# A change to a kernel

A Trainium2 kernel in raw Bass for eight cores. Each change is traced through the code before it is run; then its result is given, and at the end why.

## The inputs

From the reference program:

~~~python
D_MODEL = 1024
BATCH = 1
SEQ = 512
DEPTH = 2
N_MIXERS = 2
N_LAYERS_A = (DEPTH + N_MIXERS - 1) // N_MIXERS
N_LAYERS_B = DEPTH // N_MIXERS
D_FF = 2816
FFN_RESIDUAL_SCALE = 0.5
N_SUBLAYER_NORMS = 6
SGU_DIM = 2 * D_MODEL
SGU_GROUPS = 8
SGU_GROUP_DIM = SGU_DIM // SGU_GROUPS
CHUNK = 128
CONV_DIM = D_MODEL
CONV_WIDTH = 31
EPS = 1e-6
kernel_name = "hybrid_sgu_conformer_conv_macaron"
_drawn_inputs = setup_inputs
def setup_inputs(seed: int = 0) -> dict:
    key = jax.random.key(seed)
    ks = jax.random.split(key, 18)
    f32 = jnp.float32
    nrm = lambda k, shape, scale: (jax.random.normal(k, shape, f32) * scale).astype(f32)
    x = jax.random.normal(ks[0], (BATCH, SEQ, D_MODEL), f32)
    norm_g = 1.0 + nrm(ks[1], (DEPTH, N_SUBLAYER_NORMS, D_MODEL), 0.05)
    ff_w_gate = nrm(ks[2], (DEPTH, 2, D_MODEL, D_FF), D_MODEL ** -0.5)
    ff_w_up = nrm(ks[3], (DEPTH, 2, D_MODEL, D_FF), D_MODEL ** -0.5)
    ff_w_down = nrm(ks[4], (DEPTH, 2, D_FF, D_MODEL), D_FF ** -0.5)
    sgu_w_in = nrm(ks[5], (N_LAYERS_A, D_MODEL, 2 * SGU_DIM), D_MODEL ** -0.5)
    sgu_ln_g = 1.0 + nrm(ks[6], (N_LAYERS_A, SGU_DIM), 0.05)
    sgu_ln_b = nrm(ks[7], (N_LAYERS_A, SGU_DIM), 0.02)
    sgu_w_spatial = nrm(ks[8], (N_LAYERS_A, SGU_GROUPS, CHUNK, CHUNK), CHUNK ** -0.5)
    sgu_b_spatial = 1.0 + nrm(ks[9], (N_LAYERS_A, SGU_GROUPS, CHUNK), 0.1)
    sgu_w_out = nrm(ks[10], (N_LAYERS_A, SGU_DIM, D_MODEL), SGU_DIM ** -0.5)
    conv_w_pw1 = nrm(ks[11], (N_LAYERS_B, D_MODEL, 2 * CONV_DIM), D_MODEL ** -0.5)
    conv_w_dw = nrm(ks[12], (N_LAYERS_B, CONV_WIDTH, CONV_DIM), CONV_WIDTH ** -0.5)
    conv_b_dw = nrm(ks[13], (N_LAYERS_B, CONV_DIM), 0.02)
    conv_ln_g = 1.0 + nrm(ks[14], (N_LAYERS_B, CONV_DIM), 0.05)
    conv_ln_b = nrm(ks[15], (N_LAYERS_B, CONV_DIM), 0.02)
    conv_w_pw2 = nrm(ks[16], (N_LAYERS_B, CONV_DIM, D_MODEL), CONV_DIM ** -0.5)
    return {
        "x": x, "norm_g": norm_g,
        "ff_w_gate": ff_w_gate, "ff_w_up": ff_w_up, "ff_w_down": ff_w_down,
        "sgu_w_in": sgu_w_in, "sgu_ln_g": sgu_ln_g, "sgu_ln_b": sgu_ln_b,
        "sgu_w_spatial": sgu_w_spatial, "sgu_b_spatial": sgu_b_spatial, "sgu_w_out": sgu_w_out,
        "conv_w_pw1": conv_w_pw1, "conv_w_dw": conv_w_dw, "conv_b_dw": conv_b_dw,
        "conv_ln_g": conv_ln_g, "conv_ln_b": conv_ln_b, "conv_w_pw2": conv_w_pw2,
    }
def setup_inputs(seed=0):
    import zlib
    import numpy as np
    out = dict(_drawn_inputs(seed))
    spreads = {}
    factors = {'sgu_ln_b': 6.467, 'conv_ln_b': 5.229}
    for name, (base, spread) in spreads.items():
        noise = np.random.default_rng([zlib.crc32(name.encode()), seed]).standard_normal(out[name].shape)
        drawn = base * np.exp(spread * noise) if base else spread * noise
        out[name] = __import__('jax').numpy.asarray(drawn.astype(out[name].dtype))
    for name, factor in factors.items():
        out[name] = (out[name] * factor).astype(out[name].dtype)
    return out
~~~

## The kernel

This version passes the check below. Parts that the changes do not touch are left out, as marked.

~~~python
from contextlib import ExitStack
import numpy as np
import concourse.bass as bass
from concourse import mybir
F32 = mybir.dt.float32
F32R = mybir.dt.float32r
ACT = mybir.ActivationFunctionType
ALU = mybir.AluOpType
P = 128
CORES = 8
SEQ = 512
D_MODEL = 1024
KT = D_MODEL // P
# ... lines 14 to 17 left out
GROUPS = 8
GD = SGU_DIM // GROUPS
CHUNK = 128
TAPS = 31
EPS = 1e-6
N_NORMS = 12
OWN = SEQ // CORES
BEFORE = 32
MID = BEFORE + OWN
SLOTS = 192
BAND = 32
STRIPS = P // BAND
M, L = (0, 1, 2), (1, 2)
X = (4, 5)
XS = slice(BAND * X[0], BAND * (X[-1] + 1))
WIDE = 512
SLABS = 4
PIECE = SLABS * WIDE
HALF = WIDE // 2
Y_WIDE = D_MODEL // STRIPS
# ... lines 38 to 40 left out
QUARTER = HALF // STRIPS
TAIL = TAIL_STEPS * QUARTER
KIND, SUPERS, OUT_BANDS, OUT_CHUNKS, PRE, POST = range(6)
SUBS = [("ffn", [(n, X) for n in FFN_SUPERS], X, (3, 4, 4), 0, 1),
# ... lines 45 to 68 left out
        at = slot_of(piece)
# ... lines 70 to 95 left out
def bands_of(phase):
    if phase[0] == "in":
        return SUBS[phase[1]][SUPERS][phase[2]][1]
    return M if phase[0] == "mix" else SUBS[phase[1]][OUT_BANDS]
# ... lines 100 to 110 left out
PRE_UNITS = [["w", *X], ["w", *X, *M]] + [list(sub[SUPERS][0][1]) for sub in SUBS[2:]]
def pairs(units):
    return [tuple(units[n:n + 2]) for n in range(0, len(units), 2)]
def turn_pairs(q, n):
    steps, bands = SUBS[q][SUPERS][n]
    return (pairs([("w", s) for s in steps]) if q == 0 else []) + pairs(bands)
def turns():
    found = []
    for q, sub in enumerate(SUBS):
        found.append(("stat", q))
        if sub[KIND] == "ffn":
            found += [("turn", q, n, pair) for n in range(len(sub[SUPERS])) for pair in turn_pairs(q, n)]
            found += [("rows",)] if q == 0 else []
        elif sub[KIND] == "sgu":
            found += [("moment", 0), ("moment", 1)] + [("turn", q, 1, (band,)) for band in M]
        else:
            found += [("turn", q, 0, pair) for pair in pairs(M)] + [("taps",), ("channels", 0), ("channels", 1)]
# ... lines 128 to 142 stand in the diff
O_DW_B = O_NORM + N_NORMS * KT
O_CLN_G = O_DW_B + KT
O_CLN_B = O_CLN_G + KT
O_DW = O_CLN_B + KT
N_PARAM = O_DW + KT * TAPS
class Signal:
    def __init__(self, sem, events):
        self.sem, self.events = sem, list(events)
        self.count = {e: i + 1 for i, e in enumerate(self.events)}
        self.raised = 0
    def at(self, event):
        return self.sem, self.count[event]
    def now(self, event):
        assert self.events[self.raised] == event, (self.events[self.raised], event)
        self.raised += 1
        return self.sem
def build_trunk(nc, x_in, params, spatial, causal, sgu_gain_shift, sgu_bias, weights, out):
    with ExitStack() as ctx:
# ... lines 161 to 165 left out
        def sb(name, shape, dt=F32, at=None):
            n = 4 * int(np.prod(shape[1:]))
            return nc.alloc_sbuf_tensor_at(name, shape, dt, offset=region(n) if at is None else at)
        x_fm = sb("x_fm", [P, KT, SLOTS])
        xs = sb("xs", [P, KT, SLOTS])
        sq = sb("sq", [P, KT, SLOTS])
        add_x = sb("add_x", [P, KT, BAND])
        parts_at = region(4 * 2 * KT * P)
        x_hi = sb("x_hi", [P, KT, P], F32R, at=parts_at)
        x_lo = sb("x_lo", [P, KT, P], F32R, at=parts_at + 4 * KT * P)
# ... lines 176 to 182 stand in the diff
        h_fm = sb("h_fm", [P, FT, MID], at=mid_at)
        v = sb("v", [P, STRIPS, WIDE], at=mid_at)
        v_x = sb("v_x", [P, len(X), WIDE], at=mid_at + 4 * STRIPS * WIDE)
        u = sb("u", [P, 3, WIDE], at=mid_at + 4 * 6 * WIDE)
        gated = sb("gated", [P, 3, WIDE], at=mid_at + 4 * 9 * WIDE)
        g_fm = sb("g_fm", [P, ST, MID], at=mid_at + 4 * 12 * WIDE)
        conv_in = sb("conv_in", [P, KT, MID], at=mid_at)
        conv_y = sb("conv_y", [P, KT, OWN], at=mid_at + 4 * KT * MID)
        conv_sq = sb("conv_sq", [P, KT, OWN], at=mid_at + 4 * KT * (MID + OWN))
        z_fm = sb("z_fm", [P, KT, OWN], at=mid_at + 4 * KT * (MID + 2 * OWN))
        taps_at = mid_at + 4 * KT * (MID + 3 * OWN)
# ... lines 194 to 199 stand in the diff
        h_at = region(4 * 6 * HALF)
        h = sb("h", [P, 6, HALF], at=h_at)
        y = sb("y", [P, 3, Y_WIDE], at=h_at)
        y_w = sb("y_w", [P, D_MODEL], at=h_at + 4 * 2 * Y_WIDE)
        w_mix = sb("w_mix", [P, GROUPS, MID])
        mask = sb("mask", [P, MID])
        w_mix_x = sb("w_mix_x", [P, STRIPS, len(X), 2, BAND])
        w_spatial_x = sb("w_spatial_x", [P, len(X), 2, BAND])
        mask_x = sb("mask_x", [P, len(X), BAND])
# ... lines 209 to 216 left out
        ones = sb("ones", [P, P])
        same_token = sb("same_token", [P, BAND])
        par = sb("par", [P, N_PARAM])
        eps = sb("eps", [P, 1])
# ... lines 221 to 245 left out
        bank = [ctx.enter_context(nc.psum_tensor(f"bank{i}", [P, WIDE], F32)) for i in range(8)]
        gains = par[:, O_NORM:O_DW_B].rearrange("p (n k) -> p n k", k=KT)
        dw_b = par[:, O_DW_B:O_CLN_G].rearrange("p (k o) -> p k o", o=1)
        cln_g, cln_b = par[:, O_CLN_G:O_CLN_B], par[:, O_CLN_B:O_DW]
        dw = par[:, O_DW:N_PARAM].rearrange("p (k j) -> p k j", j=TAPS)
        def col(c):
            return slice(c, c + 1)
        def strip(g):
            return slice(BAND * g, BAND * (g + 1))
        def tokens(band, n=1):
            return slice(BAND * band, BAND * (band + n))
        def gain_row(row):
            return gains[:, row, :].rearrange("p (k o) -> p k o", o=1).broadcast_to([P, KT, BAND])
# ... lines 259 to 264 left out
        def turn_bank(use):
            return bank[TURN_BANKS[TURNS.index(use) % 2]]
# ... lines 267 to 270 left out
        def turns_of(q, n):
            return [use for use in TURNS if use[0:3] == ("turn", q, n)]
        def out_operand(q, kt, band):
            if q == 1:
                return g_fm[:, kt, tokens(band)]
            if q == 4:
                return z_fm[:, kt, tokens(band - 1)]
            return h_x[:, kt, tokens(band - X[0])] if q == 0 else h_fm[:, kt, tokens(band)]
        def sem(name):
            return ctx.enter_context(nc.semaphore(name))
        is_kind = lambda q, kind: SUBS[q][KIND] == kind
# ... lines 282 to 287 left out
        const_ready = Signal(sem("const_ready"), ["eps", "four_eps", "ones", "zero", "ident", "w_mix_x"])
        masked = Signal(sem("masked"), ["whole"] + [(g, n) for g in range(STRIPS) for n in range(len(X))])
        squared = Signal(sem("squared"), [(0, w) for w in (0, 1, "four", "two", "one")]
                         + [(q, unit, w) for q in range(1, len(SUBS)) for unit in (["w"] if q == 1 else []) + list(SUBS[q - 1][OUT_BANDS])
                            for w in ("eight", "four", "two", "one")])
        hi_done = Signal(sem("hi_done"), [(p, j) for p in FIRST_PIECES for j in range(SLABS)] + SPLIT[len(FIRST_PIECES):])
        x_hi_done = Signal(sem("x_hi_done"), [(q, k) for q in range(2) for k in range(KT)])
        h_hi_done = Signal(sem("h_hi_done"), [t for t in TURNS if t[0:2] == ("turn", 0) and t[3] != X])
# ... lines 296 to 307 stand in the diff
        xs_first = Signal(sem("xs_first"), range(KT))
        h_lo_done = Signal(sem("h_lo_done"), h_hi_done.events)
        w_step = Signal(sem("w_step"), [("stats", 0), ("stats", 1), "mv", "ms", "inv"] + [("x", k) for k in range(KT)] + ["xs"])
        rows_kept = Signal(sem("rows_kept"), ["rows"])
        made = Signal(sem("made"), [e for e in in_units if not is_kind(e[0][1], "sgu")])
        pre_scaled = Signal(sem("pre_scaled"), range(len(SUBS)))
        y_step = Signal(sem("y_step"), [(q, band, w) for q, band in out_bands for w in ("stats", "mv", "ms")])
        post_scaled = Signal(sem("post_scaled"), out_bands)
        x_step = Signal(sem("x_step"), [(q, band, w) for q, band in out_bands
                                        for w in ("gain", "x") + (("xs",) if q < LAST else ())])
        v_step = Signal(sem("v_step"), [("stats", s) for s in range(STRIPS)] + ["mv"] + [(band, w) for band in X for w in ("stats", "mv")]
                        + ["inv"] + [("norm", s) for s in range(STRIPS)] + ["mean", "off", "square", "var", "x_inv"]
                        + [(band, "norm") for band in X])
        shifted = Signal(sem("shifted"), [(band, n) for band in M for n in range(2)])
        u_step = Signal(sem("u_step"), [(band, w) for band in M for w in ("gain", "shift")])
# ... lines 323 to 333 stand in the diff
        y_turned = Signal(sem("y_turned"), out_bands)
        tap_added = Signal(sem("tap_added"), SUM_ORDER)
        def raw(piece):
            return w_raw[:, slot_of(piece)]
        def raw_quarters(q, half, j, g):
            slot = slot_of(("in", q, FFN_SUPERS[-1][0], half))
# ... lines 340 to 344 left out
        def gate_or_up(phase, band, o):
            if not is_tail(phase) or band not in bands_of(phase):
                return sums(phase, band)[:, o * HALF:(o + 1) * HALF]
            return sums(phase, band)[:, 0:2 * TAIL].rearrange("p (s o c) -> p s o c", s=TAIL_STEPS, o=2)[:, :, o, :]
        def gated_part(of, phase, band):
            if not is_tail(phase) or band not in bands_of(phase):
                return of
            return of[:, 0:TAIL].rearrange("p (s c) -> p s c", s=TAIL_STEPS)
# ... lines 353 to 364 left out
        def emptied(phase, band):
# ... lines 366 to 373 left out
            return func_done.at((phase, band)) if is_kind(phase[1], "sgu") else made.at((phase, band))
        def turn_emptied(use):
            if use[0] == "stat":
                return rooted.at(("pre", use[1]))
            if use[0] == "moment":
                return rooted.at(("vx",)) if use[1] else v_step.at("mean")
            if use[0] == "rows":
                return rows_kept.at("rows")
# ... lines 382 to 390 stand in the diff
        def _(sp):
            for n, piece in enumerate(PIECES):
                if n < 2:
                    tiles = slice(n * SLABS, (n + 1) * SLABS)
                    sp.dma_start(x_fm[:, tiles, :], x_in[:, tiles, :]).then_inc(x_loaded[n], 16)
                before = SLOT_USERS[piece][0]
# ... lines 397 to 401 left out
                if n == SGU_TABLES_AFTER:
                    sp.dma_start(w_mix[:], spatial[:, 0]).then_inc(sgu_loaded, 16)
                    sp.dma_start(mask[:], causal[:, 0]).then_inc(sgu_loaded, 16)
                    for g in range(STRIPS):
                        for i, b in enumerate(X):
                            rows = strip(b % STRIPS)
                            sp.dma_start(w_spatial_x[strip(g), i], spatial[rows, 1, 2 * g:2 * g + 2, 0:BAND]).then_inc(sgu_loaded, 16)
                            sp.dma_start(mask_x[strip(g), i], causal[rows, 1, 0:BAND]).then_inc(sgu_loaded, 16)
                        for b in M:
                            sp.dma_start(s_bias[strip(g), b], sgu_bias[strip(b), 2 * g:2 * g + 2]).then_inc(sgu_loaded, 16)
                        columns = slice(g * WIDE, (g + 1) * WIDE)
                        sp.dma_start(sgu_gain[strip(g)], sgu_gain_shift[0, columns].partition_broadcast(BAND)).then_inc(sgu_loaded, 16)
                        sp.dma_start(sgu_shift[strip(g)], sgu_gain_shift[1, columns].partition_broadcast(BAND)).then_inc(sgu_loaded, 16)
            for band in L:
                sp.wait_ge(*x_step.at((LAST, band, "x")))
                sp.dma_start(out[:, :, tokens(band - 1)], x_fm[:, :, tokens(band)]).then_inc(out_stored, 16)
            sp.wait_ge(out_stored, 16 * len(L))
        SGU_DMAS = 2 + STRIPS * (2 * len(X) + len(M) + 2)
        @block.gpsimd
        def _(pool):
            pool.memset(eps[:], EPS).then_inc(const_ready.now("eps"), 1)
            pool.memset(four_eps[:], 4 * EPS).then_inc(const_ready.now("four_eps"), 1)
            pool.memset(ones[:], 1.0).then_inc(const_ready.now("ones"), 1)
# ... lines 425 to 429 left out
            def squares_first():
                for n in range(2):
                    tiles = slice(n * SLABS, (n + 1) * SLABS)
# ... lines 433 to 435 left out
                    pool.tensor_tensor(sq[:, tiles], x_fm[:, tiles], x_fm[:, tiles], ALU.mult).then_inc(squared.now((0, n)), 1)
                for n, before, word in ((4, 1, "four"), (2, "four", "two"), (1, "two", "one")):
                    pool.wait_ge(*squared.at((0, before)))
                    pool.tensor_tensor(sq[:, 0:n], sq[:, 0:n], sq[:, n:2 * n], ALU.add).then_inc(squared.now((0, word)), 1)
            def squares(q, unit):
                at = slice(0, P) if unit == "w" else tokens(unit)
                pool.wait_ge(*(x_lo_done.at((1, KT - 1)) if unit == "w" else x_step.at((q - 1, unit, "x"))))
                pool.wait_ge(*turn_done.at(("stat", q - 1)))
                pool.tensor_tensor(sq[:, :, at], x_fm[:, :, at], x_fm[:, :, at], ALU.mult).then_inc(squared.now((q, unit, "eight")), 1)
                for n, before, word in ((4, "eight", "four"), (2, "four", "two"), (1, "two", "one")):
                    pool.wait_ge(*squared.at((q, unit, before)))
                    pool.tensor_tensor(sq[:, 0:n, at], sq[:, 0:n, at], sq[:, n:2 * n, at], ALU.add).then_inc(squared.now((q, unit, word)), 1)
# ... lines 448 to 451 left out
            whole = mask[:].rearrange("p (o t) -> p o t", o=1).broadcast_to([P, GROUPS, MID])
            pool.tensor_tensor(w_mix[:], w_mix[:], whole, ALU.mult).then_inc(masked.now("whole"), 1)
            pool.wait_ge(*masked.at("whole"))
            for g in range(STRIPS):
                for i in range(len(X)):
                    part = mask_x[strip(g), i:i + 1, :].broadcast_to([BAND, 2, BAND])
                    pool.tensor_tensor(w_mix_x[strip(g), g, i], w_spatial_x[strip(g), i], part, ALU.mult).then_inc(masked.now((g, i)), 1)
# ... lines 459 to 463 left out
        def _(act):
            act.dma_start(par[:], params).then_inc(par_loaded, 16)
            act.preload_act_table(ACT.Sqrt)
            def pre_root_of(q):
                act.wait_ge(*turn_done.at(("stat", q)))
                n = len(PRE_UNITS[q])
                act.activation(pre_root[:, 0:n], turn_bank(("stat", q))[:, 0:n], ACT.Sqrt, scale=1.0 / D_MODEL,
                               bias=eps[:]).then_inc(rooted.now(("pre", q)), 1)
            def function(phase, unit):
# ... lines 473 to 476 left out
                scale = pre_inv[:, pre_column(q, unit)]
# ... lines 478 to 488 left out
                act.activation(gated_part(gate[:, i % 2, :], phase, unit), gate_or_up(phase, unit, 0), func,
                               scale=scale).then_inc(func_done.now((phase, unit)), 1)
            def copy_turn(use):
                _, q, n, pair = use
# ... lines 493 to 523 left out
            def first_ffn():
# ... lines 525 to 551 left out
                act.activation(w_root[:], w_ms[:], ACT.Sqrt, scale=4.0, bias=four_eps[:]).then_inc(rooted.now(("post", 0, "w")), 1)
                act.wait_ge(*w_step.at("inv"))
                for n in range(2):
                    act.activation(y_w[:, n * WIDE:(n + 1) * WIDE], sums(("out", 0), ("y", n))[:], ACT.Copy,
                                   scale=w_inv[:]).then_inc(y_w_scaled.now(n), 1)
# ... lines 557 to 562 left out
            def output(q):
                ffn = is_kind(q, "ffn")
                phase = ("out", q)
                bands = SUBS[q][OUT_BANDS]
                def root(band):
                    act.wait_ge(*y_moment.at((q, band)))
                    act.activation(post_root[:, col(bands.index(band))], square_root_column(phase, band), ACT.Sqrt,
                                   scale=1.0 if ffn else 1.0 / STRIPS, bias=four_eps[:] if ffn else eps[:]).then_inc(rooted.now(("post", q, band)), 1)
                def scaled(band):
                    pos = bands.index(band)
                    act.wait_ge(*post_scaled.at((q, band)))
                    act.activation(y[:, pos, :], sums(phase, band)[:, 0:Y_WIDE], ACT.Copy,
                                   scale=post_inv[:, col(pos)]).then_inc(y_scaled.now((q, band)), 1)
                if q == LAST:
                    for step in (root, scaled):
# ... lines 578 to 580 left out
                for band in bands:
                    root(band)
                    scaled(band)
                    if q == 0:
                        hi(PLACE["in", 1, X.index(band), 0] + STRIPS - 1)
            def scaled_taps():
                act.wait_ge(*turn_copied.at(("turn", 4, 0, pairs(M)[-1])))
                for n, j in enumerate(ACT_TAPS):
                    if n >= TAP_SLOTS:
                        act.wait_ge(*tap_added.at(ACT_TAPS[n - TAP_SLOTS]))
                    for k in range(KT):
                        ins = act.activation(tap_act[:, n % TAP_SLOTS, k, :], conv_in[:, k, CONV_AT + j:CONV_AT + j + OWN], ACT.Copy,
                                             scale=dw[:, k, j:j + 1])
                    ins.then_inc(act_tap.now(j), 1)
# ... lines 595 to 597 left out
            for q, sub in enumerate(SUBS):
# ... lines 599 to 602 left out
                if is_kind(q, "sgu"):
# ... lines 604 to 606 left out
                act.preload_act_table({"ffn": ACT.Silu, "sgu": ACT.Gelu_apprx_tanh, "conv": ACT.Sigmoid}[sub[KIND]])
                for n, (steps, bands) in enumerate(sub[SUPERS]):
                    if is_kind(q, "sgu") and n == 1:
                        act.preload_act_table(ACT.Sqrt)
                        act.wait_ge(*v_step.at("mv"))
                        act.activation(v_root[:], v_mv[:, 1:2], ACT.Sqrt, bias=eps[:]).then_inc(rooted.now(("v",)), 1)
                        act.wait_ge(*turn_done.at(("moment", 1)))
                        act.activation(vx_root[:], turn_bank(("moment", 1))[:, 0:len(X)], ACT.Sqrt, scale=1.0 / STRIPS,
                                       bias=eps[:]).then_inc(rooted.now(("vx",)), 1)
                        act.preload_act_table(ACT.Gelu_apprx_tanh)
                    for unit in units_of(("in", q, n)):
                        function(("in", q, n), unit)
                    for use in turns_of(q, n):
                        copy_turn(use)
# ... lines 621 to 636 stand in the diff
        def _(dve):
            def pre_inverse(q):
                n = len(PRE_UNITS[q])
                dve.wait_ge(*rooted.at(("pre", q)))
                dve.reciprocal(pre_inv[:, 0:n], pre_root[:, 0:n]).then_inc(pre_scaled.now(q), 1)
            def gate_product(phase, unit):
                i = in_units.index((phase, unit))
                if h_turn_before(i) is not None:
                    dve.wait_ge(*turn_done.at(h_turn_before(i)))
                dve.wait_ge(*func_done.at((phase, unit)))
                dve.scalar_tensor_tensor(out=gated_part(h[:, i % 6, :], phase, unit), in0=gate_or_up(phase, unit, 1),
                                         scalar=pre_inv[:, pre_column(phase[1], unit)], in1=gated_part(gate[:, i % 2, :], phase, unit),
                                         op0=ALU.mult, op1=ALU.mult).then_inc(made.now((phase, unit)), 1)
            def h_turn_before(i):
                if i < 6 or is_kind(in_units[i - 6][0][1], "sgu"):
# ... lines 652 to 664 left out
            def x_lo_of(q, k):
                dve.wait_ge(*x_hi_done.at((q, k)))
                dve.scalar_tensor_tensor(out=x_lo[:, k, :], in0=x_fm[:, k, 0:P], scalar=gains[:, SUBS[q][PRE], k:k + 1],
                                         in1=x_hi[:, k, :].bitcast(F32), op0=ALU.mult, op1=ALU.subtract).then_inc(x_lo_done.now((q, k)), 1)
            def h_lo_after(n, i, rest=False):
                uses = [use for use in turns_of(0, n) if use in h_lo_done.count]
                for use in uses[i:] if rest else uses[i:i + 1]:
                    first, many = 2 * use[3][0][1], 2 * len(use[3])
                    src = turn_bank(use)[:].rearrange("p (k i) -> p k i", i=P)[:, 0:many, :]
# ... lines 674 to 676 left out
            def first_ffn():
# ... lines 678 to 681 left out
                for k in range(KT):
# ... lines 683 to 686 left out
                    dve.tensor_scalar(xs[:, k, XS], x_fm[:, k, XS], gains[:, SUBS[0][PRE], k:k + 1], None, ALU.mult).then_inc(xs_first.now(k), 1)
# ... lines 688 to 702 left out
                for j in range(N_OUT[0] - 1):
                    lo(PLACE["out", 0, j] + PARTS_AT)
                    h_lo_after(len(SUBS[0][SUPERS]) - 1, j)
                    if j == ROWS_AFTER:
                        dve.wait_ge(*turn_done.at(("rows",)))
                        dve.tensor_copy(rowsum[:], turn_bank(("rows",))[:, 0:6].rearrange("p (b n) -> p b n", n=2)).then_inc(rows_kept.now("rows"), 1)
            def whole_output():
# ... lines 710 to 715 left out
                dve.scalar_tensor_tensor(out=w_ms[:], in0=w_mv[:, 0:1], scalar=w_mv[:, 0:1], in1=w_mv[:, 1:2],
                                         op0=ALU.mult, op1=ALU.add).then_inc(w_step.now("ms"), 1)
                dve.wait_ge(*rooted.at(("post", 0, "w")))
                dve.reciprocal(w_inv[:], w_root[:]).then_inc(w_step.now("inv"), 1)
# ... lines 720 to 754 left out
            def new_x(q, band):
# ... lines 756 to 763 left out
                if q < LAST:
                    dve.wait_ge(*x_step.at((q, band, "x")))
                    dve.tensor_tensor(xs[:, :, at], x_fm[:, :, at], gain_row(SUBS[q + 1][PRE]), ALU.mult).then_inc(x_step.now((q, band, "xs")), 1)
# ... lines 767 to 789 left out
            def v_moments():
# ... lines 791 to 800 left out
                dve.wait_ge(*rooted.at(("v",)))
                dve.reciprocal(v_inv[:], v_root[:]).then_inc(v_step.now("inv"), 1)
                dve.wait_ge(*v_step.at("inv"))
                for s in range(STRIPS):
                    dve.tensor_scalar(v[:, s, :], v[:, s, :], v_mv[:, 0:1], v_inv[:], ALU.subtract, ALU.mult).then_inc(v_step.now(("norm", s)), 1)
                dve.wait_ge(*turn_done.at(("moment", 0)))
                dve.tensor_scalar(vx_mean[:], turn_bank(("moment", 0))[:, 0:len(X)], 1.0 / STRIPS, None, ALU.mult).then_inc(v_step.now("mean"), 1)
                dve.wait_ge(*v_step.at("mean"))
                dve.tensor_tensor(vx_off[:], vx_mv[:, :, 0], vx_mean[:], ALU.subtract).then_inc(v_step.now("off"), 1)
                dve.wait_ge(*v_step.at("off"))
                dve.tensor_tensor(vx_off[:], vx_off[:], vx_off[:], ALU.mult).then_inc(v_step.now("square"), 1)
                dve.wait_ge(*v_step.at("square"))
                dve.tensor_tensor(vx_mv[:, :, 1], vx_mv[:, :, 1], vx_off[:], ALU.add).then_inc(v_step.now("var"), 1)
                shifts(0)
                dve.wait_ge(*rooted.at(("vx",)))
                dve.reciprocal(vx_inv[:], vx_root[:]).then_inc(v_step.now("x_inv"), 1)
                dve.wait_ge(*v_step.at("x_inv"))
                for i, band in enumerate(X):
                    dve.tensor_scalar(v_x[:, i, :], v_x[:, i, :], vx_mean[:, col(i)], vx_inv[:, col(i)], ALU.subtract,
                                      ALU.mult).then_inc(v_step.now((band, "norm")), 1)
            def shifts(band):
                dve.wait_ge(*rows_kept.at("rows"))
                dve.wait_ge(*parts_used.at(SPLIT[-1]))
                for n in range(2):
                    at = slice(n * GD, (n + 1) * GD)
                    dve.tensor_scalar(u_shift[:, band, at], sgu_shift[:, at], rowsum[:, band, n:n + 1], s_bias[:, band, n:n + 1], ALU.mult,
                                      ALU.add).then_inc(shifted.now((band, n)), 1)
            def scaled_u(band):
                dve.wait_ge(*func_done.at((("in", 1, 1), band)))
                dve.tensor_tensor(gated[:, band, :], u[:, band, :], sgu_gain[:], ALU.mult).then_inc(u_step.now((band, "gain")), 1)
                dve.wait_ge(*shifted.at((band, 1)))
                dve.tensor_tensor(u[:, band, :], u[:, band, :], u_shift[:, band, :], ALU.mult).then_inc(u_step.now((band, "shift")), 1)
            def gating(band):
                dve.wait_ge(*mixed.at(band))
                dve.wait_ge(*u_step.at((band, "gain")))
                dve.tensor_tensor(gated[:, band, :], sums(("mix", 1), band)[:], gated[:, band, :], ALU.mult).then_inc(mix_step.now((band, "mul")), 1)
                dve.wait_ge(*u_step.at((band, "shift")))
                dve.wait_ge(*mix_step.at((band, "mul")))
                dve.tensor_tensor(gated[:, band, :], gated[:, band, :], u[:, band, :], ALU.add).then_inc(mix_step.now((band, "add")), 1)
            def convolution():
                for pair in pairs(M):
                    dve.wait_ge(*turn_copied.at(("turn", 4, 0, pair)))
                taken = 0
                for n, j in enumerate(OWN_TAPS):
                    dve.tensor_tensor(tap_own[:, n % 2], conv_in[:, :, CONV_AT + j:CONV_AT + j + OWN], tap_weight(j),
                                      ALU.mult).then_inc(own_tap.now((j, "mul")), 1)
                    taken = tap_products(taken, 1)
                    dve.wait_ge(*own_tap.at((j, "mul")))
                    if n:
                        dve.wait_ge(*own_tap.at((OWN_TAPS[n - 1], "add")))
                    before = conv_y[:] if n else dw_b.broadcast_to([P, KT, OWN])
                    dve.tensor_tensor(conv_y[:], tap_own[:, n % 2], before, ALU.add).then_inc(own_tap.now((j, "add")), 1)
                    taken = tap_products(taken, 1)
# ... lines 854 to 871 stand in the diff
                    j = DVE_TAPS[i]
                    if i >= TAP_SLOTS:
                        dve.wait_ge(*tap_added.at(DVE_TAPS[i - TAP_SLOTS]))
                    dve.tensor_tensor(tap_dve[:, i % TAP_SLOTS], conv_in[:, :, CONV_AT + j:CONV_AT + j + OWN], tap_weight(j),
                                      ALU.mult).then_inc(dve_tap.now(j), 1)
                return last
            dve.wait_ge(*const_ready.at("ident"))
            dve.tensor_reduce(same_token[:], ident[:].rearrange("p (g i) -> p i g", g=STRIPS), mybir.AxisListType.X,
                              ALU.add).then_inc(token_ready.now("same"), 1)
# ... lines 881 to 883 left out
            for q, sub in enumerate(SUBS):
# ... lines 885 to 887 left out
                if is_kind(q, "sgu"):
                    dve.wait_ge(sgu_loaded, 16 * SGU_DMAS)
                    v_moments()
                    for band in M[1:]:
                        shifts(band)
                    for band in M:
                        scaled_u(band)
                    for band in M:
# ... lines 896 to 900 left out
                if is_kind(q, "conv"):
# ... lines 902 to 904 left out
        def _(pe):
            def wait_turn_bank(use):
                n = TURNS.index(use)
                if n >= len(TURN_BANKS):
                    pe.wait_ge(*turn_emptied(TURNS[n - len(TURN_BANKS)]))
# ... lines 910 to 913 left out
            def in_tile(q, n, half, j, band):
# ... lines 915 to 924 left out
                for g, s in enumerate(steps):
# ... lines 926 to 930 left out
                    ins = pe.matmul(sums(phase, band)[strip(g), :], xs[:, k, tokens(band)], raw(piece)[:, j * WIDE:(j + 1) * WIDE],
                                    start=(k == 0), stop=(k == KT - 1))
                    if last and j == SLABS - 1:
                        ins.then_inc(used.now(piece), 1)
                for g in range(STRIPS if is_tail(phase) else 0):
                    ins = pe.matmul(sums(phase, band)[strip(g), 0:2 * TAIL], xs[:, k, tokens(band)], raw_quarters(q, half, j, g),
                                    start=(k == 0), stop=(k == KT - 1))
                if is_tail(phase) and last and j == SLABS - 1:
                    ins.then_inc(used.now(("in", q, steps[0], half)), TAIL_STEPS)
                    for s in steps[1:]:
                        used.now(("in", q, s, half))
                if k == KT - 1 and not last:
                    ins.then_inc(filled.now((phase, band)), 1)
# ... lines 944 to 947 left out
            def whole_tile(q, n, half, j, s):
# ... lines 949 to 958 left out
                ins = three_products(sums(phase, unit)[:], x_hi[:, k, :], x_lo[:, k, :], w_part(w_hi, piece)[:, at], w_part(w_lo, piece)[:, at],
# ... lines 960 to 962 left out
            def whole_out(j):
# ... lines 964 to 970 left out
                for kk in range(2):
                    kt = 2 * j + kk
                    for n in range(2):
                        at = slice(kk * D_MODEL + n * WIDE, kk * D_MODEL + (n + 1) * WIDE)
                        ins = three_products(sums(("out", 0), ("y", n))[:], h_hi[:, kt, :], h_lo[:, kt, :], w_part(w_hi, piece)[:, at],
                                             w_part(w_lo, piece)[:, at], kt == 0, kt == 2 * N_OUT[0] - 1)
                ins.then_inc(parts_used.now(piece), 1)
            def whole_back(n):
                pe.wait_ge(*y_w_scaled.at(n))
                wait_sums(("out", 0), ("back", n))
                for m in range(SLABS):
                    at = n * WIDE + m * P
                    ins = pe.transpose(sums(("out", 0), ("back", n))[:, m * P:(m + 1) * P], y_w[:, at:at + P], ident[:])
                ins.then_inc(w_turned.now(n), 1)
            def row_sums():
# ... lines 986 to 988 left out
                for to in M:
                    for n in range(2):
                        ins = mix_products(turn_bank(use), to, n, slice(2 * to + n, 2 * to + n + 1), True)
                ins.then_inc(turn_done.now(use), 1)
            def mix_products(into, to, n, at, of_ones):
                for g in range(STRIPS):
                    of = ones[:, 0:1] if of_ones else v[:, g, n * GD:(n + 1) * GD]
                    ins = pe.matmul(into[strip(g), at], w_mix[:, 2 * g + n, tokens(to)], of, start=True, stop=(to != 0))
                for i in range(len(X) if to == 0 else 0):
                    of = ones[:, 0:1] if of_ones else v_x[:, i, n * GD:(n + 1) * GD]
                    for g in range(STRIPS):
                        ins = pe.matmul(into[strip(g), at], w_mix_x[:, g, i, n, :], of, start=False, stop=(i == len(X) - 1))
                return ins
            def stat(q):
                use = ("stat", q)
                wait_turn_bank(use)
                for pos, unit in enumerate(PRE_UNITS[q]):
                    if q:
                        pe.wait_ge(*squared.at((q, "w" if q == 1 and unit in M else unit, "one")))
                    elif pos == 0:
                        pe.wait_ge(*squared.at((0, "one")))
                    if unit == "w":
                        pe.matmul(turn_bank(use)[:, col(pos)], sq[:, 0, 0:P], ones[:, 0:1], start=True, stop=True)
                        continue
                    for g in range(STRIPS):
                        ins = pe.matmul(turn_bank(use)[strip(g), col(pos)], sq[:, 0, tokens(unit)], ones[:, 0:1], start=True, stop=True)
                ins.then_inc(turn_done.now(use), 1)
            def turn(use):
                _, q, n, pair = use
                wait_turn_bank(use)
                if is_kind(q, "sgu"):
                    pe.wait_ge(*mix_step.at((pair[0], "add")))
                    to = turn_bank(use)[:].rearrange("p (g m i) -> p m g i", g=STRIPS, i=BAND)
                    for m in range(STRIPS):
                        ins = pe.transpose(to[:, m], gated[:, pair[0], m * P:(m + 1) * P], ident[:])
                    ins.then_inc(turn_done.now(use), 1)
                    return
                phase = ("in", q, n)
                tail_to = turn_bank(use)[:].rearrange("p (t s n) -> p t s n", t=2, n=2 * BAND)
                to = turn_bank(use)[:].rearrange("p (t g m i) -> p t m g i", t=2, g=STRIPS, i=BAND)
                for t, band in enumerate(pair):
                    pe.wait_ge(*made.at((phase, band)))
                    of = h[:, in_units.index((phase, band)) % 6, :]
                    if band not in bands_of(phase):
                        for m in range(2):
                            at = slice((2 * t + m) * P, (2 * t + m + 1) * P)
                            ins = pe.transpose(turn_bank(use)[:, at], of[:, m * P:(m + 1) * P], ident[:])
                        continue
                    if is_tail(phase):
                        strips_of = ident[:].rearrange("p (a b i) -> p b a i", a=2, b=2)
                        for s in range(TAIL_STEPS):
                            for b in range(2):
                                ins = pe.matmul(tail_to[b * QUARTER:(b + 1) * QUARTER, t, s], of[:, s * QUARTER:(s + 1) * QUARTER],
                                                strips_of[:, b], start=True, stop=True)
                        continue
                    for m in range(2):
                        ins = pe.transpose(to[:, t, m], of[:, m * P:(m + 1) * P], ident[:])
                ins.then_inc(turn_done.now(use), 1)
            def out_tiles(q, j, band):
# ... lines 1048 to 1053 left out
                for kk in range(2):
                    kt = 2 * j + kk
                    for g in range(STRIPS):
                        at = kk * D_MODEL + g * Y_WIDE
                        ins = pe.matmul(sums(phase, band)[strip(g), 0:Y_WIDE], out_operand(q, kt, band), raw(piece)[:, at:at + Y_WIDE],
                                        start=(kt == 0), stop=(kt == 2 * N_OUT[q] - 1))
                if band == bands[-1]:
                    ins.then_inc(used.now(piece), 1)
                elif j == N_OUT[q] - 1:
                    ins.then_inc(filled.now((phase, band)), 1)
            def wait_operand(q, j, band):
                if is_kind(q, "ffn"):
                    n = next(n for n, (steps, _) in enumerate(SUBS[q][SUPERS]) if j in steps)
                    pair = next(pair for pair in turn_pairs(q, n) if band in pair)
                    pe.wait_ge(*turn_copied.at(("turn", q, n, pair)))
# ... lines 1069 to 1075 stand in the diff
                for g in range(STRIPS):
                    ins = pe.matmul(square_root_column(("out", q), band)[strip(g)], same_token[:], y_ms[:, col(pos)], start=True, stop=True)
                ins.then_inc(y_moment.now((q, band)), 1)
            def turn_back(q, band):
                pe.wait_ge(*y_scaled.at((q, band)))
                pos = SUBS[q][OUT_BANDS].index(band)
                to = turned_y(("out", q), band).rearrange("p (g m i) -> p m g i", g=STRIPS, i=BAND)
                for m in range(2):
                    ins = pe.transpose(to[:, m], y[:, pos, m * P:(m + 1) * P], ident[:])
                ins.then_inc(y_turned.now((q, band)), 1)
            def v_moment(n):
                use = ("moment", n)
                wait_turn_bank(use)
                pe.wait_ge(*v_step.at("var" if n else (X[-1], "mv")))
                for g in range(STRIPS):
                    ins = pe.matmul(turn_bank(use)[strip(g), 0:len(X)], same_token[:], vx_mv[:, :, n], start=True, stop=True)
                ins.then_inc(turn_done.now(use), 1)
            def mix(to):
# ... lines 1094 to 1098 left out
                for n in range(2):
                    ins = mix_products(sums(("mix", 1), to), to, n, slice(n * GD, (n + 1) * GD), False)
                ins.then_inc(mixed.now(to), 1)
            def add_taps():
                wait_turn_bank(("taps",))
                for n, j in enumerate(SUM_ORDER):
                    made_by, slots, of = (act_tap, tap_act, ACT_TAPS) if j in ACT_TAPS else (dve_tap, tap_dve, DVE_TAPS)
                    pe.wait_ge(*made_by.at(j))
                    pe.matmul(turn_bank(("taps",))[:], ident[:], slots[:, of.index(j) % TAP_SLOTS].rearrange("p k n -> p (k n)"),
                              start=(n == 0), stop=(n == len(SUM_ORDER) - 1)).then_inc(tap_added.now(j), 1)
# ... lines 1109 to 1119 stand in the diff
                    for j in range(SLABS):
                        in_tile(q, n, half, j, band)
                        if j == 1 and pos == 0:
                            middle()
                    after(pos)
            def out_chunk(q, pieces, middle, after):
# ... lines 1126 to 1133 left out
            def one_of(uses, pos):
                if pos < len(uses):
                    turn(uses[pos])
# ... lines 1137 to 1257 left out
        before, earlier = own[0] - BEFORE + np.arange(BEFORE), np.arange(chunk * CHUNK, own[0] - BEFORE)
    elif chunk:
        before, earlier = own[0] - BEFORE + np.arange(BEFORE), np.arange((chunk - 1) * CHUNK, own[0] - BEFORE)
    else:
        before, earlier = np.full(BEFORE, -1), np.arange(0)
# ... lines 1263 to 1272 left out
def kernel(x, norm_g, ff_w_gate, ff_w_up, ff_w_down, sgu_w_in, sgu_ln_g, sgu_ln_b, sgu_w_spatial, sgu_b_spatial,
# ... lines 1274 to 1296 left out
    for core in range(CORES):
# ... lines 1298 to 1301 left out
        to, of = slots[None, :MID], slots[:, None]
# ... lines 1303 to 1308 left out
        bias = np.zeros((MID, GROUPS), b_spatial.dtype)
        mid_there = there[:MID]
        bias[mid_there] = b_spatial[:, slots[:MID][mid_there] % CHUNK].T
# ... lines 1312 to 1322 left out
~~~

## The check

Each version is built for the chip and then run in the instruction-level simulator with its race detector on. The run must end, and the outputs must be finite and agree with the reference within bounds. A version can fail by a data race, a semaphore race, a deadlock, NaN or inf, wrong values, a read of memory that it has not written, or a refusal by the build. The simulator fills memory that was never written with NaN and refuses most reads of bytes that still belong to an earlier tile. The race detector takes semaphore waits and drains, with what follows from them, as order. Queue order serves between TensorE's matmuls and transposes, except in the row-tile case below; on another engine it does not order a compute instruction's write after an earlier compute instruction's read, whatever the distance. It also counts as data races, when nothing orders them, two engines on one PSUM bank and 32-partition quadrant, reads included; two matmuls from different row tiles of one tiling mode into one bank and quadrant; and two Pool instructions in which different Q7 cores both read or both write the same 16 partitions, the cores being counted from each operand's start partition. A wait on an engine's compute instruction covers its earlier compute instructions. Most reads of SBUF or PSUM bytes last written under another tensor's name are refused, padding included.

## Change 1, to the kernel above

~~~diff
--- before.py
+++ after.py
@@ -128,15 +128,14 @@
     return found
 TURNS = turns()
 TURN_BANKS = (6, 7)
-DVE_TAPS, ACT_TAPS, OWN_TAPS = range(0, 14), range(14, 22), range(22, TAPS)
+DVE_TAPS, ACT_TAPS, OWN_TAPS = range(0, 10), range(10, 20), range(20, TAPS)
 TAP_SLOTS = 4
 CONV_AT = BEFORE - (TAPS - 1)
 def sum_order():
     order, dve, act = [], list(DVE_TAPS), list(ACT_TAPS)
     while dve or act:
         order += [dve.pop(0)] if dve else []
-        if act and (len(order) % 3 == 2 or not dve):
-            order.append(act.pop(0))
+        order += [act.pop(0)] if act else []
     return order
 SUM_ORDER = sum_order()
 O_NORM = 0
@@ -176,7 +175,7 @@
         u_shift = sb("u_shift", [P, 3, WIDE], at=parts_at)
         tap_own = sb("tap_own", [P, 2, KT, OWN], at=parts_at)
         mid_at = region(4 * max(FT * (2 * P + 2 * BAND), (6 + 3 + 3) * WIDE + ST * MID,
-                                KT * (MID + 3 * OWN) + 2 * TAP_SLOTS * KT * OWN + 3 * OWN))
+                                KT * (MID + 3 * OWN) + 2 * TAP_SLOTS * KT * OWN + 4 * OWN))
         h_hi = sb("h_hi", [P, FT, P], F32R, at=mid_at)
         h_lo = sb("h_lo", [P, FT, P], F32R, at=mid_at + 4 * FT * P)
         h_x = sb("h_x", [P, FT, 2 * BAND], at=mid_at + 8 * FT * P)
@@ -194,6 +193,7 @@
         tap_dve = sb("tap_dve", [P, TAP_SLOTS, KT, OWN], at=taps_at)
         tap_act = sb("tap_act", [P, TAP_SLOTS, KT, OWN], at=taps_at + 4 * TAP_SLOTS * KT * OWN)
         ln_at = taps_at + 8 * TAP_SLOTS * KT * OWN
+        ln_sum = sb("ln_sum", [P, 2, OWN], at=ln_at + 8 * OWN)
         ln_root = sb("ln_root", [P, OWN], at=ln_at)
         ln_inv = sb("ln_inv", [P, OWN], at=ln_at + 4 * OWN)
         gate = sb("gate", [P, 2, HALF])
@@ -296,12 +296,12 @@
         func_done = Signal(sem("func_done"), in_units)
         turn_copied = Signal(sem("turn_copied"), [t for t in TURNS if t[0] == "turn" and t not in h_hi_done.count])
         rooted = Signal(sem("rooted"), [e for q in range(len(SUBS)) for e in [("pre", q)]
-                                        + ([("v",), ("vx",)] if is_kind(q, "sgu") else []) + ([("conv",)] if is_kind(q, "conv") else [])
+                                        + ([("v",), ("vx",)] if is_kind(q, "sgu") else []) + ([("conv", b) for b in range(len(L))] if is_kind(q, "conv") else [])
                                         + ([("post", q, "w")] if q == 0 else []) + [("post", q, band) for band in SUBS[q][OUT_BANDS]]])
         y_w_scaled = Signal(sem("y_w_scaled"), range(2))
         y_scaled = Signal(sem("y_scaled"), out_bands)
         act_tap = Signal(sem("act_tap"), ACT_TAPS)
-        conv_act = Signal(sem("conv_act"), ["squares"] + [("z", k) for k in range(KT)])
+        conv_act = Signal(sem("conv_act"), [("squares", b) for b in range(len(L))] + [("z", b, k) for b in range(len(L)) for k in range(KT)])
         token_ready = Signal(sem("token_ready"), ["same"])
         lo_done = Signal(sem("lo_done"), hi_done.events)
         x_lo_done = Signal(sem("x_lo_done"), x_hi_done.events)
@@ -323,11 +323,13 @@
         mix_step = Signal(sem("mix_step"), [(band, w) for band in M for w in ("mul", "add")])
         dve_tap = Signal(sem("dve_tap"), DVE_TAPS)
         own_tap = Signal(sem("own_tap"), [(j, w) for j in OWN_TAPS for w in ("mul", "add")])
-        conv_dve = Signal(sem("conv_dve"), ["sum", "centred", "inv", "scaled"])
+        conv_dve = Signal(sem("conv_dve"), [(w, b) for words in (["sum"], ["mean", "centred"], ["var"], ["inv", "scaled"])
+                                            for b in range(len(L)) for w in words])
         used = Signal(sem("used"), PIECES)
         parts_used = Signal(sem("parts_used"), SPLIT)
         filled = Signal(sem("filled"), [(phase, band) for phase in BASE for band in bands_of(phase)[:-1] if phase[0] != "mix"])
-        turn_done = Signal(sem("turn_done"), [t for t in TURNS if t != ("taps",)])
+        turn_done = Signal(sem("turn_done"), [e for t in TURNS if t != ("taps",) for e in
+                                              ([(*t, b) for b in range(len(L))] if t[0] == "channels" else [t])])
         mixed = Signal(sem("mixed"), M)
         w_turned = Signal(sem("w_turned"), range(2))
         y_moment = Signal(sem("y_moment"), out_bands)
@@ -382,9 +384,9 @@
             if use in h_lo_done.count:
                 return h_lo_done.at(use)
             if use[0] == "taps":
-                return conv_dve.at("sum")
+                return conv_dve.at(("sum", len(L) - 1))
             if use[0] == "channels":
-                return conv_dve.at("centred") if use[1] == 0 else rooted.at(("conv",))
+                return conv_dve.at(("var" if use[1] else "mean", len(L) - 1))
             return turn_copied.at(use)
         block = ctx.enter_context(nc.Block())
         @block.sync
@@ -621,16 +623,19 @@
                 if is_kind(q, "conv"):
                     scaled_taps()
                     act.preload_act_table(ACT.Sqrt)
-                    act.wait_ge(*conv_dve.at("centred"))
-                    act.activation(conv_sq[:], conv_y[:], ACT.Square).then_inc(conv_act.now("squares"), 1)
-                    act.wait_ge(*turn_done.at(("channels", 1)))
-                    act.activation(ln_root[:], turn_bank(("channels", 1))[:, 0:OWN], ACT.Sqrt, scale=1.0 / D_MODEL,
-                                   bias=eps[:]).then_inc(rooted.now(("conv",)), 1)
+                    for b in range(len(L)):
+                        act.wait_ge(*conv_dve.at(("centred", b)))
+                        act.activation(conv_sq[:, :, strip(b)], conv_y[:, :, strip(b)], ACT.Square).then_inc(conv_act.now(("squares", b)), 1)
+                    for b in range(len(L)):
+                        act.wait_ge(*conv_dve.at(("var", b)))
+                        act.activation(ln_root[:, strip(b)], ln_sum[:, 1, strip(b)], ACT.Sqrt, scale=1.0 / D_MODEL,
+                                       bias=eps[:]).then_inc(rooted.now(("conv", b)), 1)
                     act.preload_act_table(ACT.Silu)
-                    act.wait_ge(*conv_dve.at("scaled"))
-                    for k in range(KT):
-                        act.activation(z_fm[:, k, :], conv_y[:, k, :], ACT.Silu, scale=cln_g[:, k:k + 1],
-                                       bias=cln_b[:, k:k + 1]).then_inc(conv_act.now(("z", k)), 1)
+                    for b in range(len(L)):
+                        act.wait_ge(*conv_dve.at(("scaled", b)))
+                        for k in range(KT):
+                            act.activation(z_fm[:, k, strip(b)], conv_y[:, k, strip(b)], ACT.Silu, scale=cln_g[:, k:k + 1],
+                                           bias=cln_b[:, k:k + 1]).then_inc(conv_act.now(("z", b, k)), 1)
                 act.preload_act_table(ACT.Sqrt)
                 output(q)
         @block.vector
@@ -854,18 +859,28 @@
                 dve.wait_ge(*tap_added.at(SUM_ORDER[-1]))
                 dve.wait_ge(*own_tap.at((OWN_TAPS[-1], "add")))
                 summed = turn_bank(("taps",))[:].rearrange("p (k n) -> p k n", n=OWN)
-                dve.tensor_tensor(conv_y[:], summed, conv_y[:], ALU.add).then_inc(conv_dve.now("sum"), 1)
-                dve.wait_ge(*turn_done.at(("channels", 0)))
-                dve.scalar_tensor_tensor(out=conv_y[:], in0=on_tiles(turn_bank(("channels", 0))[:, 0:OWN]), scalar=-1.0 / D_MODEL, in1=conv_y[:],
-                                         op0=ALU.mult, op1=ALU.add).then_inc(conv_dve.now("centred"), 1)
-                dve.wait_ge(*rooted.at(("conv",)))
-                dve.reciprocal(ln_inv[:], ln_root[:]).then_inc(conv_dve.now("inv"), 1)
-                dve.wait_ge(*conv_dve.at("inv"))
-                dve.tensor_tensor(conv_y[:], conv_y[:], on_tiles(ln_inv[:]), ALU.mult).then_inc(conv_dve.now("scaled"), 1)
+                for b in range(len(L)):
+                    dve.tensor_tensor(conv_y[:, :, strip(b)], summed[:, :, strip(b)], conv_y[:, :, strip(b)], ALU.add).then_inc(conv_dve.now(("sum", b)), 1)
+                for b in range(len(L)):
+                    channel_sum(0, b, "mean")
+                    dve.wait_ge(*conv_dve.at(("mean", b)))
+                    dve.scalar_tensor_tensor(out=conv_y[:, :, strip(b)], in0=on_tiles(ln_sum[:, 0, strip(b)]), scalar=-1.0 / D_MODEL,
+                                             in1=conv_y[:, :, strip(b)], op0=ALU.mult, op1=ALU.add).then_inc(conv_dve.now(("centred", b)), 1)
+                for b in range(len(L)):
+                    channel_sum(1, b, "var")
+                for b in range(len(L)):
+                    dve.wait_ge(*rooted.at(("conv", b)))
+                    dve.reciprocal(ln_inv[:, strip(b)], ln_root[:, strip(b)]).then_inc(conv_dve.now(("inv", b)), 1)
+                    dve.wait_ge(*conv_dve.at(("inv", b)))
+                    dve.tensor_tensor(conv_y[:, :, strip(b)], conv_y[:, :, strip(b)], on_tiles(ln_inv[:, strip(b)]), ALU.mult).then_inc(conv_dve.now(("scaled", b)), 1)
+            def channel_sum(n, b, word):
+                dve.wait_ge(*turn_done.at(("channels", n, b)))
+                tiles = turn_bank(("channels", n))[:, b * HALF:(b + 1) * HALF].rearrange("p (k i) -> p i k", i=BAND)
+                dve.tensor_reduce(ln_sum[:, n, strip(b)], tiles, mybir.AxisListType.X, ALU.add).then_inc(conv_dve.now((word, b)), 1)
             def tap_weight(j):
                 return dw[:, :, j:j + 1].broadcast_to([P, KT, OWN])
             def on_tiles(ap):
-                return ap.rearrange("p (o n) -> p o n", o=1).broadcast_to([P, KT, OWN])
+                return ap.rearrange("p (o n) -> p o n", o=1).broadcast_to([P, KT, BAND])
             def tap_products(first, n):
                 last = min(first + n, len(DVE_TAPS))
                 for i in range(first, last):
@@ -1069,7 +1084,7 @@
                 elif is_kind(q, "sgu"):
                     pe.wait_ge(*turn_copied.at(("turn", q, 1, (band,))))
                 else:
-                    pe.wait_ge(*conv_act.at(("z", 2 * j + 1)))
+                    pe.wait_ge(*conv_act.at(("z", band - 1, 2 * j + 1)))
             def mean_square(q, band):
                 pe.wait_ge(*y_step.at((q, band, "ms")))
                 pos = SUBS[q][OUT_BANDS].index(band)
@@ -1109,11 +1124,11 @@
             def channel_sums(n):
                 use = ("channels", n)
                 wait_turn_bank(use)
-                pe.wait_ge(*(conv_act.at("squares") if n else conv_dve.at("sum")))
                 of = conv_sq if n else conv_y
-                for k in range(KT):
-                    ins = pe.matmul(turn_bank(use)[:, 0:OWN], ones[:], of[:, k, :], start=(k == 0), stop=(k == KT - 1))
-                ins.then_inc(turn_done.now(use), 1)
+                for b in range(len(L)):
+                    pe.wait_ge(*(conv_act.at(("squares", b)) if n else conv_dve.at(("sum", b))))
+                    pe.matmul(turn_bank(use)[:, b * HALF:(b + 1) * HALF], ones[:], of[:, :, strip(b)], start=True,
+                              stop=True).then_inc(turn_done.now((*use, b)), 1)
             def in_chunk(q, n, half, middle, after):
                 bands = SUBS[q][SUPERS][n][1]
                 for pos, band in enumerate(bands):
~~~

### Trace

1. The hunks in order.
 a. Taps: `DVE_TAPS` becomes 0..9, `ACT_TAPS` 10..19, `OWN_TAPS` 20..30. `sum_order` alternates the first two.
 b. `mid_at` region: `3 * OWN` becomes `4 * OWN` in the conv term.
 c. New SBUF tensor `ln_sum` [P, 2, 64] at `ln_at + 8 * OWN`.
 d. `rooted`, `conv_act`, `conv_dve`, `turn_done`: the conv events are split by `b` in 0, 1.
 e. `turn_emptied` for taps and channels names the last `b`.
 f. ACT: squares, roots and `z_fm` per 32-token strip; the roots now read `ln_sum`, not PSUM.
 g. DVE: sum, centring, scaling per strip; a new `channel_sum` reduces a PSUM half bank into `ln_sum`.
 h. `on_tiles` now broadcasts over 32 tokens.
 i. PE: `wait_operand` waits for `("z", band - 1, 2 * j + 1)`.
 j. PE: `channel_sums` issues one matmul per `b` into columns `b * HALF` to `(b + 1) * HALF` of one bank.

2. Taps. `SUM_ORDER` is 0, 10, 1, 11, ..., 9, 19, which is 20 entries, with `start` at n = 0 and `stop` at n = 19. With 11 own taps, `tap_products` is called twice per trip, so `taken` reaches 10 after five trips. Could DVE block for ever at i = 4? It waits for `tap_added.at(0)`, the first sum, which needs only `dve_tap` 0, made on trip 0. At i = 9 it waits for tap 5, which sits after act tap 14 in the order. Act tap 14 is n = 4 on ACT and waits for `tap_added.at(10)`, the second sum. Every dependency points backwards. The slots agree because `of.index(j) % TAP_SLOTS` matches n and i on both writers.

3. `tap_own[:, n % 2]`: is it overwritten at trip n while trip n-2's add still reads it? Trip n-1 executes `dve.wait_ge(*own_tap.at((OWN_TAPS[n - 1], "add")))` with its own n, that is, the add of trip n-2, before trip n's multiply. That wait covers the read. At the end, `own_tap.at((OWN_TAPS[-1], "add"))` is tap 30's add.

4. Space for `ln_sum`. The old tail is `ln_root` (4·64 bytes) and `ln_inv` (4·64 bytes), 512 bytes. `ln_sum` begins at `ln_at + 8 * 64` = +512 and is 4·2·64 = 512 bytes long, ending at +1024. The conv term grants `4 * 4 * OWN` = 1024 bytes after the tap slots. It fits and overlaps neither neighbour. Growth is at most 256 bytes.

5. Event order in the signals. `conv_dve` expands to sum0, sum1, mean0, centred0, mean1, centred1, var0, var1, inv0, scaled0, inv1, scaled1. The DVE code raises sum0, sum1, then mean and centred for 0 and 1, then var0, var1, then inv and scaled by strip: equal. `conv_act` holds squares0, squares1, then z for strip 0 with k 0..7, then strip 1, as ACT emits them. `turn_done` receives `("channels", n, b)` through `(*use, b)`, in issue order. `rooted` has conv 0 and conv 1 between pre and post of the conv sublayer. None of these trips the assertion in `now`.

6. Shapes. HALF is 256 and KT·BAND = 8·32 = 256, so the moving operand `of[:, :, strip(b)]` fills exactly one half bank. `rearrange("p (k i) -> p i k", i=BAND)` gives [P, 32, 8], reduced over X to [P, 32], which is `ln_sum[:, n, strip(b)]`. The matmul with `ones` sums over the 128 channels of each tile, the reduce over the 8 tiles, so 1024 channels are counted; the scales `-1.0 / D_MODEL` and `1.0 / D_MODEL` stay right. Any use of `on_tiles` in the left-out lines cannot be checked.

7. SBUF hazards on `conv_y`. Centring strip 0 overwrites bytes the PE reads in channels 0, b = 0: closed by `turn_done.at(("channels", n, b))` inside `channel_sum`, before the write. Squares wait for centred. Scaling strip b overwrites bytes that the ACT Square read; DVE waits for `rooted.at(("conv", b))`, issued on ACT after both squares, and a wait on an engine's compute instruction covers its earlier compute instructions. Scaling's read of `ln_inv` is behind the wait for `inv`.

8. `z_fm`: band 1 waits for z of strip 0, tile 2j+1, and reads `tokens(0)`; band 2 takes strip 1. Later counts cover earlier tiles. That is consistent.

9. PSUM bank reuse across turns. The conv turns alternate banks: taps in one bank, channels 0 in the other, channels 1 in the taps bank. Channels 1 waits for sum 1, the last read of taps. The turn after next behind channels 0 waits for mean 1, the last read of that bank. These handovers hold.

10. PSUM within one turn. Does anything separate the two halves of the channels bank? PE runs:
 - wait sum0; matmul into columns 0:256; raise `("channels", 0, 0)`;
 - wait sum1; matmul into columns 256:512 of the same bank, over all 128 partitions; raise `("channels", 0, 1)`.
 DVE runs sum0, sum1, then `channel_sum(0, 0, "mean")`, which waits only for `turn_done.at(("channels", n, b))` with b = 0 and then reads columns 0:256 in `dve.tensor_reduce`.
 The second matmul needs sum1; the reduce needs matmul 0 and follows sum1 in DVE's stream. Neither waits for the other: the reduce names count (0, 0), not (0, 1), and the PE's second wait is for sum1, not mean0. Both touch one bank and all four quadrants.

11. Could disjoint columns excuse it? The Trainium skill's page on PSUM says that a TensorE write and a VectorE read in the same bank and quadrant collide even at different columns. The check counts the pair as a data race as well. The timing favours a real overlap: sum1's completion releases matmul 1 at the moment DVE reaches the reduce, matmul 0 having had sum1's duration to finish.

12. Channels 1 repeats the shape. The PE's second matmul waits for squares 1; DVE's `channel_sum(1, 0, "var")` waits for `("channels", 1, 0)`. Squares 1 comes after centred 1, but nothing places matmul 1 before or after the reduce for b = 0. It is a second unordered pair.

13. Does the second matmul's `start=True` harm the first half's values? The flag clears bits, not data, over the bank, and each half is one whole product with no later accumulation, so the numbers stand apart from the collision.

14. Weighing. No cyclic wait, bad value or illegal operand was found in the printed lines; the 3-D moving operand of the channel matmul is the only other slight risk, at the build. The race of step 10 is unordered on every schedule and is met first, in mean, with that of step 12 behind it. The forecast is a data race in the form of a PSUM bank conflict between the PE's strip-1 channel sum and DVE's strip-0 reduce.

Verdict before the run: it fails with a data race (chance of passing: 5 in 100).

### Result

The version failed with a data race.

~~~text
PsumBankConflict: PSUM bank conflict (core 0): DVE READ(bank7) and the earlier PE WRITE(bank7) both use PSUM bank 7, partitions 0-31, and nothing orders them: the earlier instruction is PE instruction #2782 and engine DVE is only synchronized with PE instructions through #2781.
Prior Instruction I-5314 :  PE Matmult wait:S[conv_dve]>=2 out=[dt.float32@bank7_set+256:[[512, 128], [1, 256]]] in=[dt.float32@conv_y_67_set+32:[[512, 128], [64, 8], [1, 32]], dt.float32@ones_91_set:[[128, 128], [1, 128]]] start_tensor_calc=True stop_tensor_calc=True tile_size=(128, 128) tile_position=(0, 0)  update:S[turn_done]++1
Current Instruction I-1842 : DVE TensorReduce wait:S[turn_done]>=35 out=[dt.float32@ln_sum_72_set:[[128, 128], [1, 32]]] in=[dt.float32@bank7_set:[[512, 128], [1, 32], [32, 8]]] op=AluOpType.add axis=AxisListType.X  update:S[conv_dve]++1
~~~

## Trying a fix

Step 10 found this fault: PE #2782, waiting for `conv_dve` 2 (sum 1), is strip 1's matmul into bank 7; DVE's reduce waits for `turn_done` 35, strip 0's count, covering PE only through #2781. Reducing after both matmuls also closes step 12's pair.

~~~diff
--- before.py
+++ after.py
@@ -875,5 +875,5 @@
                     dve.tensor_tensor(conv_y[:, :, strip(b)], conv_y[:, :, strip(b)], on_tiles(ln_inv[:, strip(b)]), ALU.mult).then_inc(conv_dve.now(("scaled", b)), 1)
             def channel_sum(n, b, word):
-                dve.wait_ge(*turn_done.at(("channels", n, b)))
+                dve.wait_ge(*turn_done.at(("channels", n, len(L) - 1)))
                 tiles = turn_bank(("channels", n))[:, b * HALF:(b + 1) * HALF].rearrange("p (k i) -> p i k", i=BAND)
                 dve.tensor_reduce(ln_sum[:, n, strip(b)], tiles, mybir.AxisListType.X, ALU.add).then_inc(conv_dve.now((word, b)), 1)
~~~

Every reduce now waits for the bank's second matmul, so no PE write is left beside the DVE reads. No cycle arises: channels 0 needs only sum 1, already issued on DVE, and channels 1 needs squares 1, which needs centred 1, issued before the first var. No count or space total changes. The later strip-wise steps have ordered handovers in the printed lines; a hidden fault there is the remaining risk. Chance of passing: 88 in 100.

The patched version passed the check.

The run confirms that the one changed wait cures the fault, with the n = 1 pair closed by the same line; the patched version was not run on a chip. It gives up overlap: strip 0's reduce now waits for strip 1's matmul, and for n = 1 so for its squares. "needs only sum 1" is false: `wait_turn_bank(use)` comes first, on a copy that `convolution` already waits for.

## Why change 1 failed

The rule is that two engines may not be on one PSUM bank and quadrant without order, reads included and whatever the columns; the check states it, and the Trainium skill's PSUM page says the same. Before the change each n had one count, raised by the last matmul into the bank, and its DVE or ACT reader waited for that.

A chip would be harmed if the accesses overlap: the PSUM page measured wrong data for colliding readers and status 1004. The overlap is likely here, since sum 1 releases the second matmul as DVE goes on to the reduce; it was not run on a chip.

The trace in hindsight. The forecast was right. Steps 10 and 11 decided it and hold: the split of the count left the strip-0 reduce unordered with the strip-1 matmul, and separate columns do not excuse that.

In step 2, "which needs only `dve_tap` 0" is false: `add_taps` first calls `wait_turn_bank(("taps",))`, which waits for the copy of the first conv turn pair. `convolution` waits for that copy before its first trip, so the absence of a cycle stands.

Step 12's second pair, the n = 1 matmul of strip 1 against the var reduce of strip 0, is real in the code but was not reached. The 3-D moving operand doubted in step 14 builds: I-5314 carries it. Step 6 left other uses of `on_tiles` open in left-out lines. Step 11's timing is an estimate, not run.

To carry over. When one PSUM result is split into strips that are produced and read in a pipeline, check that every write to that bank and quadrant, not only the strip's own columns, is ordered against each read by another engine: either the read waits for the write, or the write waits for the read. Strips in separate banks, or in separate quadrants, do not need this order.
